# A change to a kernel

A Trainium2 kernel in Tile. Each change is traced through the code before it is run; then its result is given, and at the end why.

## The inputs

From the reference program:

~~~python
D_MODEL = 1024
BATCH = 1
SEQ = 512
DEPTH = 2
N_EVEN = (DEPTH + 1) // 2
N_ODD = DEPTH // 2
HEAD_DIM = 64
NORM_EPS = 1e-6
LRU_WIDTH = D_MODEL // 2
LRU_BLOCKS = LRU_WIDTH // HEAD_DIM
LRU_BLOCK = LRU_WIDTH // LRU_BLOCKS
CONV_WIDTH = 4
LRU_C = 8.0
MOBA_HEADS = (D_MODEL // 2) // HEAD_DIM
MOBA_WIDTH = MOBA_HEADS * HEAD_DIM
MOBA_BLOCK = 256
MOBA_TOPK = 3
MOBA_QCHUNK = 32
EVEN_SPLITS = (LRU_WIDTH, LRU_WIDTH, MOBA_WIDTH, MOBA_WIDTH, MOBA_WIDTH, MOBA_WIDTH)
EVEN_IN = sum(EVEN_SPLITS)
EVEN_MIX = LRU_WIDTH + MOBA_WIDTH
SB_HEADS = (D_MODEL // 2) // HEAD_DIM
SB_WIDTH = SB_HEADS * HEAD_DIM
SB_QBLOCK = 128
S5_WIDTH = D_MODEL // 2
S5_GROUP = 16
S5_GROUPS = S5_WIDTH // S5_GROUP
S5_STATE = 64
ODD_SPLITS = (SB_WIDTH, SB_WIDTH, SB_WIDTH, SB_WIDTH, S5_WIDTH, S5_WIDTH)
ODD_IN = sum(ODD_SPLITS)
ODD_MIX = SB_WIDTH + S5_WIDTH
kernel_name = 'hybrid_rglru_moba_stickbreak_s5'
~~~

The reference program's inputs, by name, type and shape:

~~~text
x: float32 [1, 512, 1024]
c: float32 [1, 1024]
ev_norm: float32 [1, 1024]
ev_ada_w: float32 [1, 1024, 3072]
ev_ada_b: float32 [1, 3072]
ev_w_in: float32 [1, 1024, 3072]
ev_conv_w: float32 [1, 4, 512]
ev_conv_b: float32 [1, 512]
ev_rgate_w: float32 [1, 8, 64, 64]
ev_rgate_b: float32 [1, 8, 64]
ev_igate_w: float32 [1, 8, 64, 64]
ev_igate_b: float32 [1, 8, 64]
ev_lru_lambda: float32 [1, 512]
ev_q_norm: float32 [1, 64]
ev_k_norm: float32 [1, 64]
ev_w_out: float32 [1, 1024, 1024]
od_norm: float32 [1, 1024]
od_ada_w: float32 [1, 1024, 3072]
od_ada_b: float32 [1, 3072]
od_w_in: float32 [1, 1024, 3072]
od_q_norm: float32 [1, 64]
od_k_norm: float32 [1, 64]
od_s5_lambda_re: float32 [1, 32, 64]
od_s5_lambda_im: float32 [1, 32, 64]
od_s5_log_step: float32 [1, 32]
od_s5_b_re: float32 [1, 32, 64, 16]
od_s5_b_im: float32 [1, 32, 64, 16]
od_s5_c_re: float32 [1, 32, 16, 64]
od_s5_c_im: float32 [1, 32, 16, 64]
od_s5_d: float32 [1, 32, 16]
od_glu_w: float32 [1, 512, 1024]
od_glu_b: float32 [1, 1024]
od_w_out: float32 [1, 1024, 1024]
~~~

## The kernel

This version passes the check below. Parts that the changes do not touch are left out, as marked.

~~~python
import heapq
import math
from contextlib import ExitStack
import numpy as np
import concourse.bass as bass
import concourse.tile as tile
from concourse import mybir
from concourse._compat import with_exitstack
F32 = mybir.dt.float32
F32R = mybir.dt.float32r
I32 = mybir.dt.int32
AF = mybir.ActivationFunctionType
OP = mybir.AluOpType
AX = mybir.AxisListType
PSUM = bass.MemoryType.PSUM
# ... lines 16 to 19 left out
BIG = 2.0 ** 100
# ... lines 21 to 24 left out
SET_E, SET_L, SET_S, SET_T = "exp_and_others", "natural_log_exp_and_others", "sqrt_and_others", "trig_and_small"
# ... lines 26 to 42 left out
class View:
    __slots__ = ("buf", "ix", "p0", "pn", "chain", "dtype")
    def __init__(self, buf, ix, p0, pn, chain, dtype):
        self.buf, self.ix, self.p0, self.pn, self.chain, self.dtype = buf, ix, p0, pn, chain, dtype
# ... lines 47 to 54 left out
    def rearrange(self, pattern, **kw):
        left, right = (_tokens(s) for s in pattern.split("->"))
        sizes = dict(kw)
        for tok, n in zip(left[1:], self.ix.shape):
            known = 1
            for t in tok:
                known *= sizes.get(t, 1)
            for t in tok:
                sizes.setdefault(t, n // known)
        order = [t for tok in left[1:] for t in tok]
        full = self.ix.reshape([sizes[t] for t in order])
        want = [t for tok in right[1:] for t in tok]
        full = full.transpose([order.index(t) for t in want])
        shape = []
        for tok in right[1:]:
            n = 1
            for t in tok:
                n *= sizes[t]
            shape.append(n)
        return View(self.buf, full.reshape(shape), self.p0, self.pn, self.chain + (("r", pattern, kw),), self.dtype)
    def bitcast(self, dtype):
        return View(self.buf, self.ix, self.p0, self.pn, self.chain + (("b", dtype),), dtype)
    def to_broadcast(self, shape):
        return View(self.buf, np.broadcast_to(self.ix, tuple(shape[1:])), self.p0, self.pn,
                    self.chain + (("t", list(shape)),), self.dtype)
    def cells(self):
# ... lines 81 to 84 left out
        base = self.ix
# ... lines 86 to 124 left out
class Rec:
# ... lines 126 to 142 left out
    def buf(self, shape, dtype, tag, name=None, jump=False):
        psum = tag in self.banks
        b = Buf(shape, dtype, tag, name or tag, psum)
        b.jump = jump
        n = 1
        for s in shape[1:]:
            n *= s
        assert psum or n <= self.memory[tag][1], (tag, shape)
        return View(b, np.arange(n, dtype=np.int32).reshape(shape[1:]), 0, shape[0], (), dtype)
    def add(self, eng, method, args, kw):
        op = Op()
        op.n, op.eng, op.method, op.args = len(self.ops), eng, method, args
        op.aset = kw.pop("aset", None)
# ... lines 156 to 160 left out
        for k, a in kw.items():
            if isinstance(a, View):
                (writes if k in ("out", "accum_out") else reads).append(a)
        op.deps, op.after, op.new, op.bufs = set(), set(), [], []
        for v in reads:
            b = v.buf
            for c in v.cells():
# ... lines 168 to 170 left out
                seen = b.readers.setdefault(c, [])
                if b.psum:
                    op.deps.update(x for x in seen if self.ops[x].eng != eng)
                seen.append(op.n)
# ... lines 175 to 213 left out
    def cost(self, op, eng, method, args, kw, reads, writes):
        def size(v):
            return v.ix.size
        out = kw.get("out", args[0] if args and isinstance(args[0], View) else None)
        if eng == "tensor":
            if method == "transpose":
                return 109.0
            lhs, n = kw["lhsT"], size(kw["rhs"])
            m = size(lhs)
# ... lines 223 to 225 left out
            if "tile_position" in kw and m <= 32:
                return one
            return 4 * one
        if eng == "sync":
            op.bytes = kw["nbytes"] if "nbytes" in kw else 4 * out.pn * size(out)
            return 60.0
        n = size(out)
        aps = sum(isinstance(kw.get(x), View) for x in ("scale", "bias", "accum_out"))
        if eng == "scalar":
            return (52 if any(v.buf.psum for v in reads) else 94) + 0.833 * n + 93 * aps
        if eng == "vector":
# ... lines 237 to 241 left out
            if method == "reciprocal":
                f = 6.25
            if method == "reduce_sum":
                n = max(size(v) for v in reads)
            scalars = sum(isinstance(a, View) and a.ix.size == 1 for a in list(args[2:]) + [kw.get("scalar")])
# ... lines 247 to 253 left out
    def schedule(self, sets=None):
# ... lines 255 to 282 left out
        order = []
# ... lines 284 to 315 left out
        while left:
            best = None
            for e in self.ENGINES:
                now = clock[e]
                pick = None
                for op in cand[e].values():
# ... lines 322 to 331 left out
                    if e == "scalar" and op.aset and act_set not in op.aset:
# ... lines 333 to 345 left out
            if sw:
                act_set = op.aset[0]
                order.append(act_set)
# ... lines 349 to 365 left out
            order.append(op)
            left -= 1
            done = op.end + 200.0
            for b in op.bufs:
                b.left -= 1
                b.free_at = max(b.free_at, done)
# ... lines 372 to 383 left out
        self.order = order
        self.makespan = max(o.end for o in ops)
        return order
    def emit(self, nc, base, psum, preload):
        def real(v):
            return v.real() if isinstance(v, View) else v
        for op in self.order:
# ... lines 391 to 393 left out
            for b in op.new:
# ... lines 395 to 397 left out
                off = base + 4 * self.memory[b.tag][0][b.slot]
# ... lines 399 to 401 left out
def memory_map():
    K = 256
    m, at = {}, 0
    def region(n):
        nonlocal at
        at += n
        return at - n
    def tag(name, base, n, size):
        m[name] = [base + i * size for i in range(n)], size
    tag("x", region(16 * K), 4, D)
    tag("wst", region(8 * K), 2, 1024)
    tag("wh", region(12 * K), 3, 1024)
    tag("wl", region(12 * K), 3, 1024)
    tag("h2", region(32 * K), 16, 512)
    q, v, mm, e = region(32 * K), region(16 * K), region(16 * K), region(6 * K)
    tag("q8", q, 4, 2048)
    tag("aw", q, 3, 1024)
    tag("acc", q + 3072, 1, 1024)
    tag("v16", v, 1, 4096)
    tag("m8", mm, 2, 2048)
    tag("wm", mm, 4, 1024)
    tag("moba", e, 1, 512)
    tag("gatew", e + 512, 2, 512)
    tag("s5q", q, 4, 2048)
    tag("s5m", mm, 2, 2048)
    tag("s5e", e, 1, 1536)
    tag("sg", region(16 * K), 2, 2048)
    tag("y2", region(8 * 520), 8, 520)
    tag("gate", region(4 * K), 1, D)
    t2 = region(14 * K)
    tag("t2", t2, 7, 512)
    tag("f2", t2, 2, 512)
    spare = [t2 + i * 512 for i in range(2, 7)]
    m["u2e"] = spare + [m["y2"][0][0] + i * 512 for i in range(4)], 512
    m["u2o"] = spare + [e + i * 512 for i in range(3)], 512
# ... lines 437 to 448 stand in the diff
         "fj": (0, 1), "as": (2, 3, 4), "at": (5, 6), "av": (7,)}
def rows(ap):
    return ap.rearrange("(k p) e -> p k e", p=128)
def rows128(ap):
    return ap.rearrange("o (r p) -> (o r) p", p=128)
class Hybrid:
    def __init__(self, ins, out):
        self.A, self.out = ins, out
        memory, self.floats = memory_map()
        self.R = Rec(memory, BANKS, F32, F32R)
    def bank(self, tag):
        return self.R.buf([128, 512], F32, tag)
    def t2(self, name, dtype=F32):
        return self.R.buf([128, 512], dtype, "t2", name)
    def h2(self, name, dtype=F32R):
        return self.R.buf([128, 512], dtype, "h2", name)
    def y2(self, name, dtype=F32):
        return self.R.buf([128, 515], dtype, "y2", name)
    def one(self, tag, shape, dtype=F32):
        return self.R.buf(shape, dtype, tag, tag)
    def split(self, hi, lo, src, lo_eng="pool"):
        R = self.R
        R.scalar.copy(hi, src)
        (R.gpsimd if lo_eng == "pool" else R.vector).tensor_sub(out=lo, in0=src, in1=hi.bitcast(F32))
    def stream(self, pieces, kn=2, pool=False, tags=("wh", "wl")):
        R = self.R
        shape = [128, kn, 1024 // kn]
        st = R.buf(shape, F32, "wst")
        for c, src in pieces:
            R.sync.dma_start(st[:, :, c], src)
        hi = R.buf(shape, F32R, tags[0], "wh")
        lo = R.buf(shape, F32R, tags[1], "wl")
        if pool:
            R.gpsimd.tensor_scalar(hi, st, 1.0, 0.0, op0=OP.mult, op1=OP.add)
        else:
            R.scalar.copy(hi, st)
        R.gpsimd.tensor_sub(out=lo, in0=st, in1=hi.bitcast(F32))
        return hi, lo
    def mm3(self, out, a, b, start, stop):
        R = self.R
        R.tensor.matmul(out, lhsT=a[0], rhs=b[0], start=start, stop=False)
        R.tensor.matmul(out, lhsT=a[0], rhs=b[1], start=False, stop=False)
        R.tensor.matmul(out, lhsT=a[1], rhs=b[0], start=False, stop=stop)
    def tr(self, out, src):
        n = src.shape[0]
        self.R.tensor.transpose(out, src, self.ident[0:n, 0:n])
    def act(self, out, src, func, **kw):
        sets = {"Exp": (SET_E, SET_L), "Tanh": (SET_E,), "Ln": (SET_L,), "Sqrt": (SET_S,), "Sin": (SET_T,)}
        aset = kw.pop("aset", None) or sets.get(func)
        self.R.scalar.activation(out, src, getattr(AF, func), aset=aset, **kw)
    def setup(self):
        R, A = self.R, self.A
        early = self.t2("early")[:, 0:128]
        early.buf.grain = 8
        R.sync.dma_start(early[0:8], rows128(A['c']))
        R.sync.dma_start(early[8:16], rows128(A['ev_norm']))
        R.sync.dma_start(early[16:32], rows128(A['ev_ada_b'][:, 0:2048]))
        jp = self.R.buf([128, 128], I32, "t2", "jp")
        R.gpsimd.iota(jp, pattern=[[1, 128]], base=0, channel_multiplier=-1)
        self.ident = self.one("ident", [128, 128])
        R.vector.tensor_scalar(self.ident, jp, 0.0, None, op0=OP.is_equal)
        self.moba_mask = self.one("moba", [128, 512])
        R.vector.memset(self.moba_mask[:, 0:384], 0.0)
        R.vector.tensor_scalar(self.moba_mask[:, 384:512], jp, 0.0, BIG, op0=OP.is_gt, op1=OP.mult)
        self.sb_mask = self.one("sb_mask", [128, 128])
        R.vector.tensor_scalar(self.sb_mask, jp, 0.0, -BIG, op0=OP.is_ge, op1=OP.mult)
        self.ones = self.one("ones", [128, 128])
        R.vector.memset(self.ones, 1.0)
        self.mhalf = self.one("derived", [128, 48])
        R.vector.memset(self.mhalf[:, 40:48], -0.5)
        p = self.bank("pv")
        self.tr(p[:, 0:32], early[0:32])
# ... lines 521 to 524 left out
        th = self.R.buf([128, 8], F32, "st", "cth")
        self.act(th, c, "Tanh", scale=0.5)
# ... lines 527 to 529 left out
        R.vector.tensor_scalar(th, th, 0.5, 0.5, op0=OP.mult, op1=OP.add)
        R.vector.tensor_mul(self.cs, th, c)
        R.vector.tensor_copy(self.c32[:, :, 0:1], self.cs[:, :, None])
    def setup_late(self):
        R, A = self.R, self.A
        late = self.t2("late")[:, 0:128]
        late.buf.grain = 1
        at, where = 0, {}
        def put(name, n, src):
            nonlocal at
            R.sync.dma_start(late[at:at + n], src)
            where[name] = slice(at, at + n)
            at += n
        def twice(name, src):
            nonlocal at
            R.sync.dma_start(late[at:at + 1].rearrange("o (r d) -> o r d", r=2),
                             src[:, None, :].to_broadcast([1, 2, 64]))
            where[name] = slice(at, at + 1)
            at += 1
        put("conv_w", 16, A['ev_conv_w'][0].rearrange("j (r p) -> (j r) p", p=128))
        put("conv_b", 4, rows128(A['ev_conv_b']))
        put("rg_b", 4, A['ev_rgate_b'][0].rearrange("(r g) p -> r (g p)", g=2))
        put("ig_b", 4, A['ev_igate_b'][0].rearrange("(r g) p -> r (g p)", g=2))
        put("lam", 4, rows128(A['ev_lru_lambda']))
        twice("evq", A['ev_q_norm'])
        twice("evk", A['ev_k_norm'])
        twice("odq", A['od_q_norm'])
        twice("odk", A['od_k_norm'])
        put("od_norm", 8, rows128(A['od_norm']))
        put("od_ada", 24, rows128(A['od_ada_b']))
        put("glu_b", 8, rows128(A['od_glu_b']))
        put("s5_d", 4, A['od_s5_d'][0].rearrange("(r g) p -> r (g p)", g=8))
        p = self.bank("pv")
        self.tr(p[:, 0:at], late[0:at])
        cols = self.one("lcols", [128, 128])
        R.vector.tensor_copy(cols[:, 0:at], p[:, 0:at])
# ... lines 566 to 569 left out
        self.nglu = cols[:, at:at + 4]
# ... lines 571 to 576 left out
        self.act(e, lam, "Abs")
        self.act(e, e, "Exp", scale=-1.0)
        R.vector.tensor_scalar(u, e, 1.0, None, op0=OP.add)
        self.act(ln, u, "Ln")
        R.vector.tensor_scalar(t, u, -1.0, None, op0=OP.add)
        R.vector.tensor_scalar(g, t, 0.0, None, op0=OP.is_equal)
        R.vector.tensor_add(u, t, g)
        R.vector.tensor_add(ln, ln, g)
        R.vector.reciprocal(u, u)
# ... lines 586 to 590 left out
        R.vector.tensor_scalar(p2sp, ln, 2.0, None, op0=OP.mult)
# ... lines 592 to 598 left out
        for name in ('ev_rgate_w', 'ev_igate_w'):
            g4 = R.buf([128, 4, 128], F32, "gatew", name)
            R.gpsimd.memset(g4, 0.0)
            src = A[name][0].rearrange("(r g) i j -> g i r j", g=2)
# ... lines 603 to 611 left out
    def ada_now(self, w, vec, ab, j):
        R = self.R
        gain, b_shift, b_scale = vec
        aw = R.buf([128, 8, 256], F32, "q8", "aw")
        for s in range(2):
            c = slice(s * D + j * 128, s * D + j * 128 + 128)
            R.sync.dma_start(aw[:, :, s * 128:s * 128 + 128], rows(w[:, c]))
        p = self.bank("pt")
# ... lines 620 to 625 left out
        else:
# ... lines 627 to 630 left out
            R.scalar.copy(a0, p[:, 0:256])
        for i in range(2):
            R.tensor.matmul(p[:, 256 + i:257 + i], lhsT=a0[:, i * 128:i * 128 + 128], rhs=self.ones[:, 0:1],
                            start=True, stop=True)
        j = slice(j, j + 1)
        R.vector.tensor_add(ab[:, 0, j], p[:, 256:257], b_shift[:, j])
        R.vector.tensor_scalar(ab[:, 1, j], p[:, 257:258], b_scale[:, j], 1.0, op0=OP.add, op1=OP.add)
        R.vector.tensor_mul(ab[:, 1, j], ab[:, 1, j], gain[:, j])
    def ada_later(self, w, i, end):
        R = self.R
        held = []
        def part(k):
            aw = R.buf([128, D], F32, "aw")
            R.sync.dma_start(aw, w[k * 128:k * 128 + 128, i * D:i * D + D])
            if k == 0:
                held.append(R.buf([128, D], F32, "acc"))
            self.ada_sum(held[0], aw, k, k == 0)
        return [lambda k=k: part(k) for k in range(8)] + [lambda: end(held[0])]
    def ada_columns(self, out, bias, acc):
        p = self.R.buf([128, 512], F32, "pv", jump=True)
        for j in range(8):
            self.R.tensor.matmul(p[:, j:j + 1], lhsT=acc[:, j * 128:j * 128 + 128], rhs=self.ones[:, 0:1],
                                 start=True, stop=True)
        self.R.vector.tensor_add(out, p[:, 0:8], bias)
    def gate_sums(self, b, acc):
        R = self.R
        self.gate = R.buf([128, D], F32, "gate")
        R.sync.dma_start(self.gate, b[:, 2 * D:3 * D].to_broadcast([128, D]))
        for s in range(2):
            p = R.buf([128, 512], F32, "pv", jump=True)
            c = slice(s * 512, s * 512 + 512)
            R.tensor.matmul(p, lhsT=self.ones, rhs=acc[:, c], start=True, stop=True)
            R.vector.tensor_add(self.gate[:, c], self.gate[:, c], p)
    def gate_rows(self, col):
        R = self.R
        self.gate = R.buf([128, D], F32, "gate")
        for s in range(2):
            p = self.bank("pv")
            for i in range(4):
                k, c = 4 * s + i, slice(i * 128, i * 128 + 128)
                diag = R.buf([128, 128], F32, "st2", "diag")
                R.vector.tensor_scalar(diag, self.ident, col[:, k:k + 1], None, op0=OP.mult)
                R.tensor.matmul(p[:, c], lhsT=self.ones, rhs=diag, start=True, stop=True)
            R.scalar.copy(self.gate[:, s * 512:s * 512 + 512], p)
    def rms(self, xt, out):
        R = self.R
        st = R.buf([128, 4], F32, "st", "ms")
        ms = st[:, 2:3]
        for i in range(2):
            self.act(out[i], xt[:, i * 512:i * 512 + 512], "Square", accum_out=st[:, i:i + 1])
        R.vector.tensor_add(ms, st[:, 0:1], st[:, 1:2])
        R.vector.tensor_scalar(ms, ms, 1.0 / D, EPS, op0=OP.mult, op1=OP.add)
        R.gpsimd.tensor_tensor(out=ms, in0=ms, in1=self.mhalf[:, 40:41], op=OP.pow)
        for i in range(2):
            R.vector.tensor_scalar(out[i], xt[:, i * 512:i * 512 + 512], ms, None, op0=OP.mult)
    def h_by_channel(self, k, xn, ab, eng):
        R = self.R
        p = self.bank("pv")
        for t in range(4):
            self.tr(p[:, t * 128:t * 128 + 128], xn[:, t, k * 128:k * 128 + 128])
        hs = self.t2("hs")
        hi, lo = self.h2("hh"), self.h2("hl")
        self.modulate(hi, lo, hs, p, ab, k, eng)
        return hi, lo
    def modulate(self, hi, lo, hs, p, ab, k, eng="pool"):
        b, a = ab[:, 0, k:k + 1], ab[:, 1, k:k + 1]
        self.R.vector.tensor_scalar(hs, p, a, b, op0=OP.mult, op1=OP.add)
        self.split(hi, lo, hs, eng)
    def h_by_token(self, t, ab):
        R = self.R
        xn = [self.t2("xn") for _ in range(2)]
        self.rms(self.x[t], xn)
        cols = slice(t * 128, t * 128 + 128)
        for half in range(2):
            p = self.bank("ps")
            hs = self.t2("hs")
            for i in range(4):
                self.tr(p[:, i * 128:i * 128 + 128], xn[half][:, i * 128:i * 128 + 128])
            for i in range(4):
                k = half * 4 + i
                c = slice(i * 128, i * 128 + 128)
                self.modulate(self.h[k][0][:, cols], self.h[k][1][:, cols], hs[:, c], p[:, c], ab, k)
    def section(self, src, nk, data, evac, token, hook=None):
        banks = [self.bank("pj") for _ in range(4)]
        for kq in range(nk // 2):
            wh, wl = self.stream(src(kq))
            for b in range(4):
                for kk in range(2):
                    k = 2 * kq + kk
                    first, last = k == 0, k == nk - 1
                    if token:
                        self.mm3(banks[b], data(k, b), (wh[:, kk, :], wl[:, kk, :]), first, last)
                    else:
                        c = slice(b * 128, b * 128 + 128)
                        self.mm3(banks[b], (wh[:, kk, c], wl[:, kk, c]), data(k, b), first, last)
                if kq == nk // 2 - 1:
                    evac(b, banks[b])
            if hook:
                hook(kq)
    def section_by_bank(self, src, data, evac, token, order):
        ws = [self.stream(src(kq), pool=True) for kq in range(2)]
        for b in order:
            p = self.bank("fj")
            for k in range(4):
                wh, wl = ws[k // 2]
                if token:
                    self.mm3(p, data(k, b), (wh[:, k % 2, :], wl[:, k % 2, :]), k == 0, k == 3)
                else:
                    c = slice(b * 128, b * 128 + 128)
                    self.mm3(p, (wh[:, k % 2, c], wl[:, k % 2, c]), data(k, b), k == 0, k == 3)
            evac(b, p)
    def proj(self, w, cols, evac, token, stride=False, hook=None):
        cols = cols if isinstance(cols, tuple) else (cols,)
        n = 512 // len(cols)
        def src(kq):
            return [(slice(i * n, i * n + n), w[kq * 256:kq * 256 + 256, c0:c0 + n].rearrange("(k p) e -> p k e", p=128))
                    for i, c0 in enumerate(cols)]
        def data(k, b):
# ... lines 749 to 751 left out
            s = slice(b, None, 4) if stride else slice(b * 128, b * 128 + 128)
            return h[0][:, s], h[1][:, s]
        self.section(src, 8, data, evac, token, hook)
    def half(self, w, c0, evac, hook):
        banks = [self.bank("pj") for _ in range(2)]
        for kh in range(2):
            ws = self.stream([(slice(0, 256), rows(w[kh * 512:kh * 512 + 512, c0:c0 + 256]))], 4)
            for b in range(2):
                for kk in range(4):
                    k = 4 * kh + kk
                    self.mm3(banks[b], [x[:, kk, b * 128:b * 128 + 128] for x in ws], self.h[k], k == 0, k == 7)
# ... lines 763 to 765 left out
    def evac_silu(self, out):
        def evac(b, p):
            th = self.R.buf([128, 512], F32, "n2", "th")
            self.act(th, p, "Tanh", scale=0.5)
            self.R.vector.scalar_tensor_tensor(out=out[:, b, :], in0=th, scalar=1.0, in1=p, op0=OP.add, op1=OP.mult)
        return evac
    def evac_qk(self, q, k, half, gains):
        R = self.R
        def evac(t, p):
            qn = R.buf([128, 512], F32, "n2", "qn")
            self.act(qn, p, "Square")
            ms = R.buf([128, 8], F32, "st", "qms")
# ... lines 778 to 780 left out
            R.vector.tensor_mul(qn.rearrange("p (h d) -> p h d", h=8), p.rearrange("p (h d) -> p h d", h=8),
                                ms[:, :, None].to_broadcast([128, 8, 64]))
            pt = self.bank("pt")
            for i in range(4):
                self.tr(pt[:, i * 128:i * 128 + 128], qn[:, i * 128:i * 128 + 128])
            cols = slice(t * 128, t * 128 + 128)
            for i, (z, gain) in enumerate(zip((q, k), gains)):
                src = pt[:, i * 256:i * 256 + 256].rearrange("p (r t) -> p r t", r=2)
                hi, lo = (x[:, 2 * half:2 * half + 2, cols] for x in z)
                self.act(hi, src, "Copy", scale=gain)
                R.vector.scalar_tensor_tensor(out=lo, in0=src, scalar=gain, in1=hi.bitcast(F32),
                                              op0=OP.mult, op1=OP.subtract)
        return evac
    def evac_v(self, v):
        R = self.R
        def evac(t, p):
            pp = p.rearrange("p (r e d) -> p r e d", r=4, e=2)
            hi = v[:, t].rearrange("p r (s d) -> p r s d", s=4)[:, :, 0::3, :]
            lo = v[:, t].rearrange("p r (s d) -> p r s d", s=4)[:, :, 1:3, :]
            R.scalar.copy(hi, pp)
            R.vector.tensor_sub(out=lo, in0=pp, in1=hi.bitcast(F32))
        return evac
    def lru(self, xl, sg):
        R, P = self.R, self.P
# ... lines 805 to 807 left out
        for b in range(4):
# ... lines 809 to 815 left out
            pr, pi = self.bank("ps"), self.bank("ps")
            R.tensor.matmul(pr, lhsT=self.gates[0][:, b, :], rhs=xc, start=True, stop=True)
            R.tensor.matmul(pi, lhsT=self.gates[1][:, b, :], rhs=xc, start=True, stop=True)
            c = slice(b, b + 1)
            self.act(pr, pr, "Tanh", scale=0.5, bias=self.hrg[:, c])
            self.act(pi, pi, "Tanh", scale=0.5, bias=self.hig[:, c])
            self.act(E[:, b], pr, "Exp", scale=self.m4sp[:, c], bias=self.m4sp[:, c])
            self.act(S[:, b], pr, "Tanh", scale=self.p2sp[:, c], bias=self.p2sp[:, c])
            R.vector.scalar_tensor_tensor(out=xc, in0=pi, scalar=1.0, in1=xc, op0=OP.add, op1=OP.mult)
            xcs.append(xc)
        self.act(S, S, "Sqrt", scale=0.25)
        for b in range(4):
            R.vector.scalar_tensor_tensor(out=S[:, b], in0=E[:, b], scalar=1.0, in1=S[:, b], op0=OP.add, op1=OP.mult)
            R.gpsimd.tensor_mul(out=xcs[b], in0=S[:, b], in1=xcs[b])
            hs = xl[b][:, 0:512]
            R.vector.tensor_tensor_scan(out=hs, data0=E[:, b], data1=xcs[b], initial=0.0, op0=OP.mult, op1=OP.add)
            R.vector.scalar_tensor_tensor(out=sg[:, b], in0=hs, scalar=0.5, in1=sg[:, b], op0=OP.mult, op1=OP.mult)
        mh = R.buf([128, 4, 512], F32R, "m8", "mlh")
        ml = R.buf([128, 4, 512], F32R, "m8", "mll")
# ... lines 835 to 899 stand in the diff
            c = slice(s * 512, s * 512 + 512)
            def src(kq):
                return [(slice(0, 512), rows(w[r0 + kq * 256:r0 + kq * 256 + 256, c]))]
            def data(k, b):
                return mix[0][:, k, b * 128:b * 128 + 128], mix[1][:, k, b * 128:b * 128 + 128]
            def evac(t, p):
                xs = self.x[t][:, c]
                og = R.buf([128, 512], F32, "f2", "og")
# ... lines 908 to 927 stand in the diff
        return self.R.buf([128, 4, 512], F32, "sg", name)
    def background(self, us):
        self.R.offset = us * 1000.0
    def even(self):
        R, A = self.R, self.A
        w, aw = A['ev_w_in'][0], A['ev_ada_w'][0]
        self.x = []
        for t in range(4):
            xt = R.buf([128, D], F32, "x")
            R.sync.dma_start(xt, A['x'][0, t * 128:t * 128 + 128, :])
            self.x.append(xt)
        xn = R.buf([128, 4, D], F32, "v16", "xn")
        ab = R.buf([128, 3, 8], F32, "ab")
        self.h = []
        for t in range(4):
            self.rms(self.x[t], [xn[:, t, 0:512], xn[:, t, 512:1024]])
        xl = []
        def evac_xl(b, p):
            t = self.y2("xl")
            R.gpsimd.memset(t[:, 0:3], 0.0)
            R.scalar.copy(t[:, 3:515], p)
            xl.append(t)
        bx, bg = [self.bank("pj") for _ in range(4)], [self.bank("ps") for _ in range(2)]
        ws, wg = {}, {}
        def weights(k):
            if k % 2 == 0 and k < 8:
                ws[k // 2] = self.stream([(slice(0, 512), rows(w[k * 128:k * 128 + 256, 0:512]))])
            if k % 4 == 0 and k < 8:
                wg[k // 4] = self.stream([(slice(0, 256), rows(w[k * 128:k * 128 + 512, 512:768]))], 4)
        for k in range(8 + 2):
            if k < 8:
                self.ada_now(aw, self.even_vec, ab, k)
            weights(k - 1)
            k -= 2 - 2
            if 0 <= k < 8:
                self.h.append(self.h_by_channel(k, xn, ab, "vector" if k < 1 else "pool"))
# ... lines 964 to 966 left out
            for b in range(4):
                self.mm3(bx[b], [x[:, k % 2, b * 128:b * 128 + 128] for x in ws[k // 2]], self.h[k], k == 0, k == 7)
            for b in range(2):
                self.mm3(bg[b], [x[:, k % 4, b * 128:b * 128 + 128] for x in wg[k // 4]], self.h[k], k == 0, k == 7)
# ... lines 971 to 973 left out
        sgl, sga = self.sg_tile("sgl"), self.sg_tile("sga")
        for b in range(2):
            self.evac_silu(sgl)(b, bg[b])
        self.ab_odd = R.buf([128, 3, 8], F32, "ab")
# ... lines 978 to 980 left out
        units = self.ada_later(aw, 2, lambda s: self.gate_sums(A['ev_ada_b'], s))
        for i, bias in enumerate(biases):
            units += self.ada_later(A['od_ada_w'][0], i, lambda s, i=i, bias=bias: self.ada_columns(ob[:, i], bias, s))
        units.append(lambda: R.vector.scalar_tensor_tensor(out=ob[:, 1], in0=ob[:, 1], scalar=1.0, in1=gain,
                                                           op0=OP.add, op1=OP.mult))
        def step(n):
            def hook(kq):
                for _ in range(n):
                    if units:
                        units.pop(0)()
            return hook
        self.proj(w, (768, 2560), lambda b, p: self.evac_silu(sgl if b < 2 else sga)((b + 2) % 4, p), False, hook=step(3))
        self.background(20)
        mixl = self.lru(xl, sgl)
        self.background(0)
        v = R.buf([128, 4, 4, 256], F32R, "v16", "v")
        self.proj(w, 2048, self.evac_v(v), True, hook=step(3))
        self.half(w, 2816, lambda b, p: self.evac_silu(sga)(b + 2, p), step(3))
        q, k = self.qk_tiles()
        for half in range(2):
            self.proj(w, (1024 + 256 * half, 1536 + 256 * half),
                      self.evac_qk(q, k, half, (self.q_gain[0], self.k_gain[0])), True, hook=step(3))
# ... lines 1003 to 1022 stand in the diff
        self.s5_prepare()
        v = R.buf([128, 4, 4, 256], F32R, "v16", "v")
        self.proj(w, 1024, self.evac_v(v), True)
        ut = R.buf([128, 16, 2, 4, 16], F32, "s5q", "ut")
        def evac_u(i, p):
            R.scalar.copy(ut[:, :, :, i, :], p.rearrange("c (r g n) -> c r g n", r=16, g=2))
        self.proj(w, 2048, evac_u, True, stride=True)
        self.s5_begin()
        self.s5_quarter(0, ut)
        sgb = self.sg_tile("sgb")
        self.proj(w, 1536, self.evac_silu(sgb), False)
        self.s5_quarter(1, ut)
        self.s5_quarter(2, ut)
        sgs = self.sg_tile("sgs")
        self.proj(w, 2560, self.evac_silu(sgs), False)
        self.s5_quarter(3, ut)
        self.gate_rows(self.ab_odd[:, 2])
        q, k = self.qk_tiles()
# ... lines 1041 to 1053 stand in the diff
        ml = R.buf([128, 4, 512], F32R, "m8", "msl")
        L = (SET_L, SET_E)
        for s in range(2):
            held = {}
            def evac(b, p):
                m = 2 * s + b % 2
                if b < 2:
                    held[m] = R.buf([128, 512], F32, "f2", "zval")
                    self.act(held[m], p, "Identity", bias=gb[:, m:m + 1])
                    return
                z = held[m]
                self.act(p, p, "Exp", scale=-1.0, bias=self.nglu[:, m:m + 1], aset=L)
                self.act(p, p, "Ln", bias=1.0)
                self.act(p, p, "Exp", scale=-1.0, aset=L)
                R.vector.tensor_mul(z, p, z)
                R.vector.scalar_tensor_tensor(out=z, in0=z, scalar=0.5, in1=sg[:, m, :], op0=OP.mult, op1=OP.mult)
                self.split(mh[:, m], ml[:, m], z)
            def src(kq):
                r = w[kq * 256:kq * 256 + 256, :].rearrange("(k p) (g e) -> p k g e", p=128, g=2)
                return [(slice(g * 256, g * 256 + 256), r[:, :, g, s * 256:s * 256 + 256]) for g in range(2)]
            self.section_by_bank(src, lambda k, b: y[k], evac, False, (0, 2, 1, 3))
        return mh, ml
    def s5_scalars(self, p3):
        R = self.R
        N = 48
        S = self.one("s5s", [128, N, 16])
        R.vector.tensor_copy(S[:, 0:3], p3[:, 0:48].rearrange("p (i r) -> p i r", i=3))
        names = {n: i for i, n in enumerate(("lre", "lim", "step", "a1r", "a2r", "a3r", "a4r", "a1i", "a2i", "a3i", "a4i"))}
# ... lines 1082 to 1095 left out
        mul, add, sub = OP.mult, OP.add, OP.subtract
# ... lines 1097 to 1101 left out
        self.act(v("step"), v("step"), "Exp")
        tt("lrs", "lre", "step", mul)
        tt("th", "lim", "step", mul)
        self.act(v("dec"), v("lrs"), "Exp")
# ... lines 1106 to 1111 left out
        self.act(v("hs"), v("th"), "Sin", scale=0.5)
# ... lines 1113 to 1133 left out
        R.vector.reciprocal(v("t0"), v("t0"))
# ... lines 1135 to 1144 left out
    def s5_load(self):
        R, A = self.R, self.A
        st = R.buf([128, 512], F32, "n2", "s5in")[0:16, 0:384].rearrange("p (i s) -> p i s", i=3)
        R.sync.dma_start(st[:, 0], A['od_s5_lambda_re'][0].rearrange("(r g) p -> r (g p)", g=2))
        R.sync.dma_start(st[:, 1], A['od_s5_lambda_im'][0].rearrange("(r g) p -> r (g p)", g=2))
        ls = R.buf([16, 2], F32, "st", "s5ls")
        R.sync.dma_start(ls, A['od_s5_log_step'].rearrange("o (r g) -> (o r) g", g=2))
        R.vector.tensor_copy(st[:, 2].rearrange("r (g p) -> r g p", g=2), ls[:, :, None].to_broadcast([16, 2, 64]))
        p = self.bank("pv")
        for i in range(3):
            self.tr(p[:, 16 * i:16 * i + 16], st[:, i, :])
        self.s5_scalars(p)
    def cmul(self, out_r, out_i, ar, ai, br, bi, tmp):
        R = self.R
        for eng, out, (x, y), (z, w), t, op in ((R.vector, out_r, (ar, br), (ai, bi), tmp[0], OP.subtract),
# ... lines 1160 to 1163 left out
    def pack(self, tag, **shapes):
        n = sum(math.prod(s) for s in shapes.values())
        whole, at, out = self.R.buf([128, n], F32, tag, "_".join(shapes)), 0, []
        for s in shapes.values():
            z = whole[:, at:at + math.prod(s)]
# ... lines 1169 to 1172 left out
            at += math.prod(s)
        return out
    def s5_prepare(self):
        R, A = self.R, self.A
# ... lines 1177 to 1183 left out
        for b, n in ((Br, 'od_s5_b_re'), (Bi, 'od_s5_b_im')):
            R.sync.dma_start(b, A[n][0].rearrange("(r g) p i -> (g p) r i", g=2), nbytes=1 << 20)
        for ri, (n, m, cc) in enumerate((('od_s5_c_re', M0, Cr), ('od_s5_c_im', M1, Ci))):
            R.gpsimd.memset(Cp[ri], 0.0)
            ct = m.rearrange("p r c -> p (r c)").rearrange("p (q e s) -> p q e s", q=4, e=2)
            src = A[n][0].rearrange("(q g) o p -> (g o) q p", q=4)
            for e in range(2):
                R.sync.dma_start(ct[:, :, e, :], src, nbytes=1 << 18)
            p = self.bank("pt")
            for q in range(4):
                self.tr(p[:, q * 128:q * 128 + 128], ct[:, q].rearrange("p e s -> p (e s)"))
            pc = p.rearrange("p (r g o) -> p r g o", r=16, g=2)
            for g in range(2):
                h = slice(64 * g, 64 * g + 64)
                R.vector.tensor_copy(cc[h], pc[h, :, g, :])
                if ri == 0:
                    R.scalar.copy(Cp[ri][h, :, g, :], pc[h, :, g, :])
                else:
                    R.scalar.mul(Cp[ri][h, :, g, :], pc[h, :, g, :], -1.0)
        def full(n):
            return v(n)[:, :, None].to_broadcast([128, 16, 16])
# ... lines 1205 to 1209 left out
        for k in range(7):
            n = 1 << k
            for h in range(2 if n == 64 else 1):
                r = slice(8 * h, 8 * h + 8) if n == 64 else slice(0, 16)
                m = 8 if n == 64 else 16
                br, bi = (v("u%d%s" % (4 << k, x))[:, r, None].to_broadcast([128, m, n]) for x in "ri")
# ... lines 1216 to 1222 left out
        R = self.R
# ... lines 1224 to 1233 left out
    def s5_quarter(self, q, ut):
        R, v = self.R, self.s5_v
# ... lines 1236 to 1244 left out
        rs = slice(4 * q, 4 * q + 4)
        for i, b in enumerate((Bbr, Bbi)):
            R.gpsimd.tensor_copy(G[i][:, :, 3, :], b[:, rs, :])
        def over(b, n):
            return b[:, rs, None, :].to_broadcast([128, 4, n, 16])
        def power(i, n):
            a = self.s5_pow[i][:, rs, 0:n]
            a = a[:, :, ::-1] if n == 3 else a
            return a[:, :, :, None].to_broadcast([128, 4, n, 16])
        def scratch(n):
            return [m[:, 0:64 * n].rearrange("p (r l i) -> p r l i", r=4, l=n) for m in (flat0, flat1)]
        self.cmul(G[0][:, :, 0:3, :], G[1][:, :, 0:3, :], power(0, 3), power(1, 3), over(Bbr, 3), over(Bbi, 3),
                  scratch(3))
        self.cmul(O[0], O[1], power(0, 4), power(1, 4), over(Cr, 4), over(Ci, 4), scratch(4))
        for g in range(2):
            h = slice(64 * g, 64 * g + 64)
            for ri in range(2):
                R.scalar.copy(Wp[ri][h, :, g], G[ri][h])
                if ri == 0:
                    R.scalar.copy(Op[ri][h, :, g], O[ri][h])
                else:
                    R.scalar.mul(Op[ri][h, :, g], O[ri][h], -1.0)
        for ri in range(2):
            p = self.bank("ps")
            for r in range(4):
                self.tr(p[:, r * 128:r * 128 + 128], flat(Wp[ri], r))
            R.scalar.copy(W[ri].rearrange("p r s -> p (r s)"), p)
        p = self.bank("pt")
        for r in range(4):
            self.tr(p[:, r * 128:r * 128 + 128], ut[:, 4 * q + r].rearrange("p g i n -> p (g i n)"))
        R.scalar.copy(ug.rearrange("p r s -> p (r s)"), p)
        V = [self.bank("ps") for _ in range(2)]
# ... lines 1277 to 1281 left out
        cq, sq = ec[:, rs], es[:, rs]
# ... lines 1283 to 1288 left out
        tt(out=M1, in0=V[1], in1=M1, op=OP.subtract)
        for m in (M0, M1):
            for r in range(4):
                R.vector.tensor_tensor_scan(
                    out=m[:, r, :], data0=v("rho")[:, 4 * q + r:4 * q + r + 1].to_broadcast([128, 128]),
                    data1=m[:, r, :], initial=0.0, op0=OP.mult, op1=OP.add)
        s = slice(0, 127)
# ... lines 1296 to 1301 left out
        tt(out=n0, in0=n0, in1=V[0][:, :, s], op=OP.subtract)
        tt(out=n1, in0=n1, in1=V[1][:, :, s], op=OP.add)
        pk = self.bank("pv")
# ... lines 1305 to 1310 left out
        R.scalar.copy(Kx[:, 3, :, 0:3, :], kk[:, :, 0:3, :])
        R.vector.scalar_tensor_tensor(out=Kx[:, 3, :, 3, :], in0=mask, scalar=self.P["s5_d"][:, q:q + 1],
                                      in1=kk[:, :, 3, :], op0=OP.mult, op1=OP.add)
        for j in range(3):
            R.scalar.copy(Kx[:, j, :, 0:j + 1, :], Kx[:, 3, :, 3 - j:4, :])
        pt = self.bank("pt")
        for j in range(4):
            self.tr(pt[:, j * 128:j * 128 + 128], flat(Kx, j))
        R.scalar.copy(Tq.rearrange("p r g j o -> p j (r g) o"), pt.rearrange("p (j s o) -> p j s o", j=4, s=8))
        py = self.bank("pv")
# ... lines 1321 to 1325 left out
        R.scalar.copy(yt.rearrange("p j s o -> p s j o"), py.rearrange("p (s j o) -> p s j o", s=8, j=4))
        p = self.bank("pt")
        for j in range(4):
            self.tr(p[:, j * 128:j * 128 + 128], yt[:, j].rearrange("p s o -> p (s o)"))
        pj = p.rearrange("p (j c) -> p j c", j=4)
        ys = R.buf([128, 2, 512], F32R, "ys")
        self.s5_out.append([ys[:, i] for i in range(2)])
        hi, lo = (ys[:, i].rearrange("p (c j) -> p j c", j=4) for i in range(2))
        R.scalar.copy(hi, pj)
        R.vector.tensor_sub(out=lo, in0=pj, in1=hi.bitcast(F32))
# ... lines 1336 to 1344 left out
    R = m.record()
# ... lines 1346 to 1368 left out
~~~

## The check

Each version is built for the chip and then run in the instruction-level simulator with its race detector on. The run must end, and the outputs must be finite and agree with the reference within bounds. A version can fail by a data race, a semaphore race, a deadlock, NaN or inf, wrong values, a read of memory that it has not written, or a refusal by the build. The simulator fills memory that was never written with NaN and refuses most reads of bytes that still belong to an earlier tile. Tile gives a tile its slot at its first write; tiles of one tag take their slots in the order in which the code first writes them, while other ready work may be reordered; a deadlock over slots is found when the kernel is built. The race detector takes semaphore waits and drains, with what follows from them, as order. Queue order serves between TensorE's matmuls and transposes, except in the row-tile case below; on another engine it does not order a compute instruction's write after an earlier compute instruction's read, whatever the distance. It also counts as data races, when nothing orders them, two engines on one PSUM bank and 32-partition quadrant, reads included; two matmuls from different row tiles of one tiling mode into one bank and quadrant; and two Pool instructions in which different Q7 cores both read or both write the same 16 partitions, the cores being counted from each operand's start partition. A wait on an engine's compute instruction covers its earlier compute instructions. Most reads of SBUF or PSUM bytes last written under another tensor's name are refused, padding included.

## Change 1, to the kernel above

~~~diff
--- before.py
+++ after.py
@@ -437,12 +437,13 @@
     tag("n2", t2, 3, 512)
     tag("s5t", t2 + 3 * 512, 1, 2048)
     tag("ys", m["y2"][0][0], 4, 1024)
-    tag("wt", m["h2"][0][0], 4, 2048)
+    tag("wt", m["h2"][0][0], 16, 512)
     for name, n in (("ident", 128), ("sb_mask", 128), ("ones", 128), ("diag", 256), ("cs", 8), ("ecols", 32),
                     ("lcols", 128), ("derived", 48), ("s5s", 768), ("kmask", 32)):
         tag(name, region(n), 1, n)
+    tag("yb", m["s5s"][0][0], 3, 256)
     tag("st2", m["diag"][0][0], 2, 128)
-    for name, n, size in (("ab", 2, 24), ("st", 16, 8)):
+    for name, n, size in (("ab", 2, 24), ("st", 16, 8), ("sm", 6, 16)):
         tag(name, region(n * size), n, size)
     return m, at
 BANKS = {"pj": (0, 1, 2, 3), "ps": (4, 5), "pt": (6,), "pv": (7,),
@@ -835,65 +836,74 @@
         for b in range(4):
             self.split(mh[:, b], ml[:, b], sg[:, b])
         return mh, ml
-    def scores(self, q, k, hd, i):
-        pr, base = hd // 2, 64 * (hd % 2)
+    def scores(self, q, k, heads, i):
         n = (i + 1) * 128
-        r = slice(base, base + 64)
-        s = self.bank("as")
-        self.mm3(s[:, 0:n], (q[0][r, pr, i * 128:i * 128 + 128], q[1][r, pr, i * 128:i * 128 + 128]),
-                 (k[0][r, pr, 0:n], k[1][r, pr, 0:n]), True, True)
-        return s, n
-    def weights_moba(self, s, n):
-        R = self.R
-        st = R.buf([128, 4], F32, "st", "smst")
-        R.vector.tensor_tensor_reduce(out=s[:, 0:n], in0=s[:, 0:n], in1=self.moba_mask[:, 512 - n:512], scale=1.0,
-                                      scalar=3.0e38, op0=OP.add, op1=OP.min, accum_out=st[:, 0:1])
-        w = R.buf([128, 512], F32, "u2e", "w")
-        self.act(w[:, 0:n], s[:, 0:n], "Exp", scale=-1.0, bias=st[:, 0:1], accum_out=st[:, 1:2])
-        R.vector.reciprocal(st[:, 2:3], st[:, 1:2])
-        R.gpsimd.tensor_scalar(w[:, 0:n], w[:, 0:n], st[:, 2:3], 0.0, op0=OP.mult, op1=OP.add)
+        s = self.bank("as")[:, 0:len(heads) * n].rearrange("p (h n) -> p h n", h=len(heads))
+        t = slice(i * 128, i * 128 + 128)
+        for j, hd in enumerate(heads):
+            pr, base = hd // 2, 64 * (hd % 2)
+            r = slice(base, base + 64)
+            self.mm3(s[:, j], (q[0][r, pr, t], q[1][r, pr, t]), (k[0][r, pr, 0:n], k[1][r, pr, 0:n]), True, True)
+        return s
+    def weights_moba(self, s, g, n):
+        R = self.R
+        st = R.buf([128, 12], F32, "sm", "smst")
+        w = R.buf([128, g, n], F32, "u2e", "w")
+        for j in range(g):
+            R.vector.tensor_tensor_reduce(out=s[:, j], in0=s[:, j], in1=self.moba_mask[:, 512 - n:512], scale=1.0,
+                                          scalar=3.0e38, op0=OP.add, op1=OP.min, accum_out=st[:, j:j + 1])
+            self.act(w[:, j], s[:, j], "Exp", scale=-1.0, bias=st[:, j:j + 1], accum_out=st[:, 4 + j:5 + j])
+        R.vector.reciprocal(st[:, 8:8 + g], st[:, 4:4 + g])
+        for j in range(g):
+            R.gpsimd.tensor_scalar(w[:, j], w[:, j], st[:, 8 + j:9 + j], 0.0, op0=OP.mult, op1=OP.add)
         return w
-    def weights_stick(self, s, n):
+    def weights_stick(self, s, g, n):
         R = self.R
         L = (SET_L, SET_E)
-        R.vector.tensor_add(s[:, n - 128:n], s[:, n - 128:n], self.sb_mask)
-        e, c = (R.buf([128, 512], F32, "u2o", x) for x in ("sbe", "sbc"))
-        self.act(e[:, 0:n], s[:, 0:n], "Abs")
-        self.act(e[:, 0:n], e[:, 0:n], "Exp", scale=-1.0, aset=L)
-        self.act(e[:, 0:n], e[:, 0:n], "Ln", bias=1.0)
-        R.vector.scalar_tensor_tensor(out=e[:, 0:n], in0=s[:, 0:n], scalar=0.0, in1=e[:, 0:n], op0=OP.max, op1=OP.add)
-        R.vector.tensor_tensor_scan(out=c[:, 0:n][:, ::-1], data0=self.ones[:, 0:1].to_broadcast([128, n]),
-                                    data1=e[:, 0:n][:, ::-1], initial=0.0, op0=OP.mult, op1=OP.add)
-        R.vector.tensor_tensor(out=c[:, 0:n], in0=s[:, 0:n], in1=c[:, 0:n], op=OP.subtract)
-        self.act(c[:, 0:n], c[:, 0:n], "Exp", aset=L)
-        return c
+        m = slice(n - 128, n)
+        R.vector.tensor_tensor(out=s[:, :, m], in0=s[:, :, m], in1=self.sb_mask[:, None, :].to_broadcast([128, g, 128]),
+                               op=OP.add)
+        u = R.buf([128, g, n], F32, "u2o", "u")
+        self.act(u, s, "Abs")
+        self.act(u, u, "Exp", scale=-1.0, aset=L)
+        self.act(u, u, "Ln", bias=1.0)
+        R.vector.scalar_tensor_tensor(out=u, in0=s, scalar=0.0, in1=u, op0=OP.min, op1=OP.subtract)
+        for j in range(g):
+            R.vector.tensor_tensor_scan(out=u[:, j, 0:n - 1][:, ::-1], data0=s[:, j, 1:n][:, ::-1],
+                                        data1=u[:, j, 0:n - 1][:, ::-1], initial=BIG, op0=OP.add, op1=OP.subtract)
+        self.act(u[:, :, 0:n - 1], u[:, :, 0:n - 1], "Exp", scale=-1.0, aset=L)
+        R.gpsimd.memset(u[:, :, n - 1:n], 0.0)
+        return u
     def attend(self, q, k, v, sg, mix, weights, scratch):
         R = self.R
-        for pr in range(4):
-            y = scratch(pr)
-            for e in range(2):
-                hd = 2 * pr + e
-                wh, wl = (R.buf([128, 4, 512], F32R, "wt", x) for x in ("wth", "wtl"))
-                for i in range(4):
-                    s, n = self.scores(q, k, hd, i)
-                    w = weights(s, n)
-                    pt = self.bank("at")
+        for i in range(4):
+            t = slice(i * 128, i * 128 + 128)
+            g, n = (4, 2, 1, 1)[i], (i + 1) * 128
+            for half in range(2):
+                held = []
+                for h0 in range(4 * half, 4 * half + 4, g):
+                    w = weights(self.scores(q, k, range(h0, h0 + g), i), g, n).rearrange("p h n -> p (h n)")
+                    wh, wl = (R.buf([128, g * n], F32R, "wt", x) for x in ("wth", "wtl"))
+                    pt = self.bank("at")[:, 0:g * n]
+                    for kt in range(g * n // 128):
+                        self.tr(pt[:, kt * 128:kt * 128 + 128], w[:, kt * 128:kt * 128 + 128])
+                    R.scalar.copy(wh, pt)
+                    R.vector.tensor_sub(out=wl, in0=pt, in1=wh.bitcast(F32))
+                    held += [(h0 + j, j * n, wh, wl) for j in range(g)]
+                pv = self.bank("av").rearrange("p (r e t) -> p r e t", r=2, e=2)
+                for hd, c0, wh, wl in held:
+                    pr, e = hd // 2, hd % 2
                     for kt in range(i + 1):
-                        self.tr(pt[:, kt * 128:kt * 128 + 128], w[:, kt * 128:kt * 128 + 128])
-                    pt = pt[:, 0:n].rearrange("p (a b) -> p a b", b=128)
-                    hi, lo = (z[:, 0:i + 1, i * 128:i * 128 + 128] for z in (wh, wl))
-                    R.scalar.copy(hi, pt)
-                    R.vector.tensor_sub(out=lo, in0=pt, in1=hi.bitcast(F32))
-                pv = self.bank("av")
-                for kt in range(4):
-                    va, c = v[:, kt, pr, e * 128:e * 128 + 128], slice(kt * 128, 512)
-                    R.tensor.matmul(pv[:, c], lhsT=va, rhs=wh[:, kt, c], start=(kt == 0), stop=False)
-                    R.tensor.matmul(pv[:, c], lhsT=va, rhs=wl[:, kt, c], start=False, stop=(kt == 3))
-                mine, other = (slice(0, 64), slice(64, 128)) if e == 0 else (slice(64, 128), slice(0, 64))
-                R.scalar.copy(y[mine], pv[other])
-                R.vector.tensor_add(out=y[mine], in0=pv[mine], in1=y[mine])
-            R.vector.scalar_tensor_tensor(out=y, in0=y, scalar=0.5, in1=sg[:, pr, :], op0=OP.mult, op1=OP.mult)
-            self.split(mix[0][:, pr, :], mix[1][:, pr, :], y)
+                        va, c = v[:, kt, pr, e * 128:e * 128 + 128], slice(c0 + kt * 128, c0 + kt * 128 + 128)
+                        R.tensor.matmul(pv[:, pr % 2, e], lhsT=va, rhs=wh[:, c], start=(kt == 0), stop=False)
+                        R.tensor.matmul(pv[:, pr % 2, e], lhsT=va, rhs=wl[:, c], start=False, stop=(kt == i))
+                rs = slice(2 * half, 2 * half + 2)
+                y = scratch(rs, t)
+                for e, (mine, other) in enumerate(((slice(0, 64), slice(64, 128)), (slice(64, 128), slice(0, 64)))):
+                    R.scalar.copy(y[mine], pv[other, :, e])
+                    R.vector.tensor_tensor(out=y[mine], in0=pv[mine, :, e], in1=y[mine], op=OP.add)
+                R.vector.scalar_tensor_tensor(out=y, in0=y, scalar=0.5, in1=sg[:, rs, t], op0=OP.mult, op1=OP.mult)
+                self.split(mix[0][:, rs, t], mix[1][:, rs, t], y)
     def out_filler(self, w, r0, mix, gate):
         R = self.R
         for s in range(2):
@@ -908,20 +918,26 @@
                 R.vector.tensor_mul(og, p, gate[:, c])
                 R.gpsimd.tensor_add(out=xs, in0=xs, in1=og)
             self.section_by_bank(src, data, evac, True, range(4))
-    def out_last(self, w, r0, mix, gate, order, done):
+    def out_last(self, w, r0, mix, gate, done):
         R = self.R
         ws = [[self.stream([(slice(0, 512), rows(w[r0 + kq * 256:r0 + kq * 256 + 256, s * 512:s * 512 + 512]))],
-                           tags=(("wh", "wl"), ("wm", "wm"))[s]) for kq in range(2)] for s in range(2)]
-        for t, s in order:
-            p = self.bank("pj")
-            for k in range(4):
-                m = [z[:, k, t * 128:t * 128 + 128] for z in mix]
-                self.mm3(p, m, [z[:, k % 2, :] for z in ws[s][k // 2]], k == 0, k == 3)
-            c = slice(s * 512, s * 512 + 512)
-            xs = self.x[t][:, c]
-            R.vector.tensor_mul(p, p, gate[:, c])
-            R.vector.tensor_add(out=xs, in0=xs, in1=p)
-            done(t, s)
+                           pool=True, tags=(("wh", "wl"), ("wm", "wm"))[s]) for kq in range(2)] for s in range(2)]
+        for t in range(4):
+            for s in range(2):
+                p = self.bank("fj" if t < 3 else "pj")
+                for k in range(4):
+                    m = [z[:, k, t * 128:t * 128 + 128] for z in mix]
+                    self.mm3(p, m, [z[:, k % 2, :] for z in ws[s][k // 2]], k == 0, k == 3)
+                c = slice(s * 512, s * 512 + 512)
+                xs = self.x[t][:, c]
+                if t < 3:
+                    og = R.buf([128, 512], F32, "f2", "og")
+                    R.vector.tensor_mul(og, p, gate[:, c])
+                    R.gpsimd.tensor_add(out=xs, in0=xs, in1=og)
+                else:
+                    R.vector.tensor_mul(p, p, gate[:, c])
+                    R.vector.tensor_add(out=xs, in0=xs, in1=p)
+                done(t, s)
     def qk_tiles(self):
         return [[self.R.buf([128, 4, 512], F32R, "q8", n) for _ in range(2)] for n in "qk"]
     def sg_tile(self, name):
@@ -1003,20 +1019,17 @@
         while units:
             units.pop(0)()
         ya = self.sg_tile("ya")
-        self.attend(q, k, v, sga, q, self.weights_moba, lambda pr: ya[:, pr, :])
+        self.attend(q, k, v, sga, q, self.weights_moba, lambda rs, t: ya[:, rs, t])
         self.out_filler(A['ev_w_out'][0], 0, mixl, self.gate)
         self.background(10)
         self.s5_load()
         self.background(0)
-        seen = set()
         def done(t, s):
-            seen.add((t, s))
-            if (t, 1 - s) in seen:
+            if s == 1:
                 if t == 0:
                     self.h = [(self.h2("hh"), self.h2("hl")) for _ in range(8)]
                 self.h_by_token(t, self.ab_odd)
-        self.out_last(A['ev_w_out'][0], 512, q, self.gate,
-                      ((0, 0), (1, 0), (0, 1), (1, 1), (2, 0), (2, 1), (3, 0), (3, 1)), done)
+        self.out_last(A['ev_w_out'][0], 512, q, self.gate, done)
     def odd(self):
         R, A = self.R, self.A
         w = A['od_w_in'][0]
@@ -1041,13 +1054,13 @@
         for half in range(2):
             self.proj(w, (256 * half, 512 + 256 * half),
                       self.evac_qk(q, k, half, (self.q_gain[1], self.k_gain[1])), True)
-        self.attend(q, k, v, sgb, q, self.weights_stick, lambda pr: R.buf([128, 512], F32, "s5s", "yb"))
+        self.attend(q, k, v, sgb, q, self.weights_stick, lambda rs, t: R.buf([128, 2, 128], F32, "yb"))
         mixs = self.glu(self.s5_out, sgs)
         self.out_filler(A['od_w_out'][0], 512, mixs, self.gate)
         def done(t, s):
             c = slice(s * 512, s * 512 + 512)
             R.sync.dma_start(self.out[0, t * 128:t * 128 + 128, c], self.x[t][:, c], nbytes=128 * 2048)
-        self.out_last(A['od_w_out'][0], 0, q, self.gate, [(t, s) for s in range(2) for t in range(4)], done)
+        self.out_last(A['od_w_out'][0], 0, q, self.gate, done)
     def glu(self, y, sg):
         R, w, gb = self.R, self.A['od_glu_w'][0], self.P["glu_b"]
         mh = R.buf([128, 4, 512], F32R, "m8", "msh")
~~~

### Trace

1. The hunks, in order.
- Memory map: "wt" goes from 4 slots of 2048 floats to 16 of 512. "yb" (3 × 256) lies over s5s. "sm" adds 6 × 16 floats.
- `scores` takes a list of heads and puts up to four in one "as" bank.
- `weights_moba` uses [128, g, n] tiles with per-head statistics.
- `weights_stick` uses one u tile and a new scan.
- `attend` loops over query block i first, then half, then head group. It uses banks at, av, as.
- `out_last` loops t then s, on banks fj/pj with an "og" from f2, and streams through Pool.
- `even`/`odd` change the scratch lambdas and `done`.

2. Sizes. For i = 0, 1, 2, 3, g = 4, 2, 1, 1 and n = 128, 256, 384, 512, so g·n = 512, 512, 384, 512. One bank holds 512 fp32 and a u2e/u2o slot holds 512 floats. "wt" spans 16 × 512 = 8192 floats, as 4 × 2048 did. "sm" holds 12 of its 16 floats. "yb" uses 3 × 256 = 768, exactly s5s. The only growth is 96 floats. All fit.

3. "wt" slots held at once. `held` keeps wh and wl per group: i = 0 has one group per half (2 tiles), i = 1 has two (4), and i = 2, 3 have four (8). With 16 slots, even two halves of 8 coexist, so no slot cycle arises here.

4. Does `mix`, which is `q`, overwrite something still needed? The write is `mix[0][:, rs, t]`, with rs the pairs of this half and t the columns of block i. Later reads of q take `q[0][r, pr, t]` with larger i, or the other half's pairs. k is a separate buffer. In trip i = 0, half = 0, columns 0–127 of pairs 0, 1 are written and half 1 reads pairs 2, 3. The slices are disjoint.

5. Stick weights. `op0=OP.min, op1=OP.subtract` gives u = min(s,0) − ln(1+e^−|s|), the log-sigmoid. The scan computes L_j = (s_{j+1} + L_{j+1}) − u_j from BIG. Column n−1 is masked in every row (`is_ge`, column ≥ row), so s_{n−1} rounds to −2^100 and s + BIG = 0 exactly. For a masked j, u_j = −BIG, L_j = BIG and the weight is 0. At the first unmasked j, L_j = −u_j, so the weight is sigmoid(s_j). After that L grows by softplus(s_{j+1}), since L_{j+1} + s_{j+1} is the running softplus sum. This equals the old exp(s − c). Row 0 of i = 0 has all weights 0, and column n−1 is filled by `memset`. The algebra holds with no inf − inf. The scan takes one PSUM input (s) and one SBUF input (u), which is legal.

6. Moba weights. `accum_out=st[:, j:j + 1]` is the minimum for head j and `bias=st[:, j:j + 1]` reads it. Sums go to 4+j and reciprocals to 8+j. Columns 4 to 3+g are all written before `reciprocal` reads them. The Pool operation touches w and st only, no PSUM.

7. Accumulation bits in av. Each head's target is `pv[:, pr % 2, e]`, 128 columns. For pr = 0, e = 0 the group runs from start at kt = 0 to stop at kt = i before the next head begins. A later `start` clears bits but keeps data, and a finished group adds nothing more. All four regions are written before evacuation. `va` has 128 rows, so these are full-height matmuls, and the bits are handled correctly.

8. The same question for `scores`, first trip of attend in `even`: i = 0, half = 0, h0 = 0, heads 0..3, n = 128. One bank is taken: `s = self.bank("as")[:, 0:len(heads) * n]`. Each head's mm3 is issued whole before the next head's, so in that order the bits do no harm.
- Head 0: `base = 64 * (hd % 2)` = 0, operands on partitions 0–63, output in columns 0–127, output partitions 0–127.
- Head 1: base = 64, operands on partitions 64–127, output in columns 128–255, output partitions 0–127 of the same bank.
- Heads 2 and 3 repeat rows 0–63 and rows 64–127.

9. Are heads 0 and 1 different row tiles? The contraction is over 64 partitions, at start partition 0 or 64. The tensor-engine page of the Trainium skill says the row position comes from where lhsT and rhs start in SBUF, so these are 64-row tiles at 0 and 64 of one tiling mode. Its PSUM page says two TensorE writes from different row tiles of one mode into one bank and quadrant collide, and that disjoint columns do not help. Here all four quadrants are shared.

10. Does a line order them? Head 0's third matmul (`lhsT=a[1]`, rows 0–63) is followed by head 1's first (rows 64–127). Neither reads the other's output, and no Vector or Scalar operation stands between them within one `scores` call. Tile gives two TensorE instructions in one tensor queue order only, and that does not serve across row tiles. `Rec` might move an unrelated matmul between them. Its dependency lines are partly left out, but the printed code inserts no wait between same-engine writes. A chance wait on q's or k's producer could cover only those producers, not head 0's matmuls.

11. Comparison with the removed code. `scores(self, q, k, hd, i)` took a fresh "as" bank per head, so both row tiles never wrote one bank without an evacuation between them. Dropping the per-head bank takes that separation away. It recurs at i = 1 (g = 2, heads 0 and 1) and in every other half and in `odd`. For i = 2, 3, g = 1 leaves one row tile per bank.

12. Remaining places. `R.scalar.copy(y[mine], pv[other, :, e])` moves 64 partitions at a 64 start, as before. The add has one PSUM input. `out_last` at t < 3 mirrors `out_filler`: Vector reads PSUM, Pool adds SBUF operands only. `done` fires at s = 1, after both halves of x[t] are written. Cross-tag reuse (yb over s5s, f2 over t2) rests on `schedule` lines left out, and nothing printed shows a break.

13. Weighing. The arithmetic, sizes and slots close. The unordered pair in step 8 arises in the first score group of the even layer, on every build where no chance wait separates the heads, and many such pairs follow. The forecast is that the race detector reports two matmuls from row tiles 0 and 64 writing one PSUM bank and quadrant.

Verdict before the run: it fails with a data race (chance of passing: 6 in 100).

### Result

The version failed with a data race.

~~~text
PsumBankConflict: PSUM bank conflict (core 0): PE WRITE(bank4_62) and the earlier PE WRITE(bank4_62) both use PSUM bank 4, partitions 0-31, and nothing orders them: the earlier instruction is PE instruction #711 and engine PE is only synchronized with PE instructions through #641. PSUM collision: two Tensor Engine matmuls from different row tiles (stationary operands at SBUF partitions 0 and 64, tiling mode 64x128) write the same PSUM bank quadrant (partitions 0-127 and 0-127) without ordering. The PE array runs different row tiles of one tiling mode concurrently; on trn2 this is NRT error 1004 (PSUM_COLLISION) at 4 or more fp32 columns per matmul and silently wrong sums at 1-2 columns.
Prior Instruction I-1508 :  PE Matmult out=[dt.float32@bank4_62_set:[[512, 128], [1, 128]]] in=[dt.float32r@k_1013_1347_set:[[2048, 64], [1, 128]], dt.float32r@q_1012_1340_set:[[2048, 64], [1, 128]]] start_tensor_calc=False stop_tensor_calc=True tile_size=(64, 128) tile_position=(0, 0) 
Current Instruction I-1509 :  PE Matmult out=[dt.float32@bank4_62_set+128:[[512, 128], [1, 128]]] in=[dt.float32r@k_1013_1347_set+131072:[[2048, 64], [1, 128]], dt.float32r@q_1011_1333_set+131072:[[2048, 64], [1, 128]]] start_tensor_calc=True stop_tensor_calc=False tile_size=(64, 128) tile_position=(64, 0) 
~~~

## Trying a fix

Steps 8 to 11 found it: PE #711 is I-1508, the last matmul of a head at tile_position (0, 0). I-1509, at (64, 0) and column +128, writes the same bank 4. Heads sharing a bank need equal `hd % 2`.

~~~diff
--- before.py
+++ after.py
@@ -880,8 +880,8 @@
             t = slice(i * 128, i * 128 + 128)
             g, n = (4, 2, 1, 1)[i], (i + 1) * 128
+            held = []
             for half in range(2):
-                held = []
-                for h0 in range(4 * half, 4 * half + 4, g):
-                    w = weights(self.scores(q, k, range(h0, h0 + g), i), g, n).rearrange("p h n -> p (h n)")
+                for h0 in ((0, 1), ())[half] if g == 4 else range(4 * half, 4 * half + 4 // g):
+                    w = weights(self.scores(q, k, range(h0, h0 + 2 * g, 2), i), g, n).rearrange("p h n -> p (h n)")
                     wh, wl = (R.buf([128, g * n], F32R, "wt", x) for x in ("wth", "wtl"))
                     pt = self.bank("at")[:, 0:g * n]
@@ -890,7 +890,7 @@
                     R.scalar.copy(wh, pt)
                     R.vector.tensor_sub(out=wl, in0=pt, in1=wh.bitcast(F32))
-                    held += [(h0 + j, j * n, wh, wl) for j in range(g)]
+                    held += [(h0 + 2 * j, j * n, wh, wl) for j in range(g)]
                 pv = self.bank("av").rearrange("p (r e t) -> p r e t", r=2, e=2)
-                for hd, c0, wh, wl in held:
+                for hd, c0, wh, wl in [z for z in held if z[0] // 4 == half]:
                     pr, e = hd // 2, hd % 2
                     for kt in range(i + 1):
~~~

Groups become 0,2,4,6 and 1,3,5,7 at i = 0, then 0,2, 1,3, 4,6 and 5,7 at i = 1, so each bank sees one row tile between evacuations. At i = 0 four of the 16 wt slots stay held across both halves, and all scores precede the writes of mix. The added risk is small; a fault hidden behind the first, likely in the left-out schedule of overlapping tags, weighs more. Chance of passing: 79 in 100.

The patched version passed the check.

The pass confirms that same-parity groups remove the conflict; the patched version was not run on a chip. The patch cures the fault: no wait is added, and the groups keep four, two and one heads. At i = 0 it gives up finishing half 0 before half 1's scores. "Need equal" is too strong, since an ordering wait between the parities would serve too. The forecast's worry about `schedule` was a guess at left-out lines; no such fault showed.

## Why change 1 failed

The rule, from the PSUM page of the Trainium skill and the message: row tiles of one tiling mode may not write one bank and quadrant unordered, and queue order does not serve. Before the change each head had its own "as" tile, evacuated before its bank was used again. A chip would be harmed: the page measured error 1004 at 4 or more fp32 columns, and each of the two matmuls in the message writes 128.

The trace in hindsight. The forecast was right, for the right cause. Steps 8 and 10 decided it, with the row tiles named in step 9.

Step 1 says that `even` and `odd` change `done`. Only `even` changes it; `odd` keeps its `done` and stops passing an order to `out_last`.

Step 5 is false in "L grows by softplus(s_{j+1})": the scan gives L_j − L_{j+1} = s_{j+1} − u_j. Its conclusion, equality with the old exp(s − c), still holds.

Step 9 credits the PSUM page with "disjoint columns do not help" for row tiles. The page says that of pairs of different engines; for row tiles it names one bank and quadrant.

Step 10 rested partly on left-out `Rec` lines; the message settles it by naming adjacent instructions with no wait.

Step 12's "`done` fires at s = 1" fits only `even`, whose `done` acts under `if s == 1`. `out_last` calls `done(t, s)` for both s, and in `odd` each call stores one half of x[t]. Step 12 also left cross-tag reuse open on unseen lines; the patched version keeps those tags, and the check found no break there.

To carry over. When a change packs several heads' matmuls into one PSUM bank, compare the start partitions of their contraction operands. Heads at partitions 0 and 64 are different row tiles, and neither disjoint columns nor TensorE queue order makes them safe in a shared bank and quadrant. Separate banks, or a wait of the second matmul on the first, would.
